# A change to a kernel

A Trainium2 kernel in raw Bass. Each change is traced through the code before it is run; then its result is given, and at the end why.

## The inputs

From the reference program:

~~~python
D_MODEL = 1024
BATCH = 1
SEQ = 256
DEPTH = 2
N_META = 16
CHUNK = 128
RET_HEADS = 8
RET_DK = D_MODEL // (2 * RET_HEADS)
RET_DV = 2 * RET_DK
SB_HEADS = 8
SB_DH = D_MODEL // (2 * SB_HEADS)
D_FF = ((8 * D_MODEL // 3 + 255) // 256) * 256
ROPE_BASE = 10000.0
EPS = 1e-6
COL_SIZES = [RET_HEADS * RET_DK, RET_HEADS * RET_DK, RET_HEADS * RET_DV, RET_HEADS * RET_DV,
             SB_HEADS * SB_DH, SB_HEADS * SB_DH, SB_HEADS * SB_DH, D_MODEL, D_MODEL]
D_IN = int(sum(COL_SIZES))
SPLITS = [int(s) for s in np.cumsum(COL_SIZES)[:-1]]
kernel_name = "hybrid_retention_stickbreaking_macaron"
_drawn_inputs = setup_inputs
def setup_inputs(seed: int = 0) -> dict:
    key = jax.random.key(seed)
    ks = jax.random.split(key, 20)
    f32 = jnp.float32
    def w(k, shape, fan_in):
        return jax.random.normal(k, shape, f32) * fan_in ** -0.5
    def gain(k, shape):
        return 1.0 + 0.01 * jax.random.normal(k, shape, f32)
    return {
        "x": jax.random.normal(ks[0], (BATCH, SEQ, D_MODEL), f32),
        "meta": jax.random.normal(ks[1], (N_META, D_MODEL), f32),
        "ffn1_norm": gain(ks[2], (DEPTH, D_MODEL)),
        "ffn1_w_gu": w(ks[3], (DEPTH, D_MODEL, 2 * D_FF), D_MODEL),
        "ffn1_w_down": w(ks[4], (DEPTH, D_FF, D_MODEL), D_FF),
        "mix_norm": gain(ks[5], (DEPTH, D_MODEL)),
        "w_in": w(ks[6], (DEPTH, D_MODEL, D_IN), D_MODEL),
        "ret_gn": gain(ks[7], (DEPTH, RET_HEADS * RET_DV)),
        "w_ret_proj": w(ks[8], (DEPTH, RET_HEADS * RET_DV, D_MODEL), RET_HEADS * RET_DV),
        "w_sb_proj": w(ks[9], (DEPTH, SB_HEADS * SB_DH, D_MODEL), SB_HEADS * SB_DH),
        "w_out": w(ks[10], (DEPTH, D_MODEL, D_MODEL), D_MODEL),
        "ffn2_norm": gain(ks[11], (DEPTH, D_MODEL)),
        "ffn2_w_gu": w(ks[12], (DEPTH, D_MODEL, 2 * D_FF), D_MODEL),
        "ffn2_w_down": w(ks[13], (DEPTH, D_FF, D_MODEL), D_FF),
        "final_norm": gain(ks[14], (D_MODEL,)),
    }
def setup_inputs(seed=0):
    import zlib
    import numpy as np
    out = dict(_drawn_inputs(seed))
    spreads = {}
    factors = {'ffn1_norm': 7.91, 'mix_norm': 5.114, 'ret_gn': 8.0, 'ffn2_norm': 8.0, 'final_norm': 5.756}
    for name, (base, spread) in spreads.items():
        noise = np.random.default_rng([zlib.crc32(name.encode()), seed]).standard_normal(out[name].shape)
        drawn = base * np.exp(spread * noise) if base else spread * noise
        out[name] = __import__('jax').numpy.asarray(drawn.astype(out[name].dtype))
    for name, factor in factors.items():
        out[name] = (out[name] * factor).astype(out[name].dtype)
    return out
~~~

## The kernel

This version passes the check below. Parts that the changes do not touch are left out, as marked.

~~~python
from contextlib import ExitStack
import concourse.bass as bass
import numpy as np
from concourse import mybir
F32 = mybir.dt.float32
F32R = mybir.dt.float32r
ALU = mybir.AluOpType
ACT = mybir.ActivationFunctionType
P = 128
D = 1024
DEPTH = 2
N_META = 16
SEQ = 256
T = N_META + SEQ
HEADS = 8
DK = 64
DV = 128
# ... lines 18 to 20 left out
FC = D_FF // P
ITERS = FC // 2
BLOCKS = 8
PIECE = BLOCKS * P
RING = 4
TOK = [(0, P), (P, P), (2 * P, T - 2 * P)]
TAIL, TAIL0 = T - 2 * P, 2 * P
TILES = TOK[:2]
SEG = [0, T]
SCORES = T + (T - P)
# ... lines 31 to 33 left out
U_Q, U_K, U_V, U_G, U_SK, U_SV, U_GB, U_Y = 0, 2, 4, 8, 12, 14, 22, 26
# ... lines 35 to 38 left out
Y_STEPS = [(j, kind, pr, half) for j, (kind, pr) in enumerate(Y_UNITS) for half in range(2 if kind == "r" else 1)]
Y_BANKS = [0, 2, 4]
S_Y = 2 * U_Y
# ... lines 42 to 49 left out
RET0, SB0 = 24, 37
# ... lines 51 to 64 left out
def trunk(nc, stream, h_in, gn_gains, tables, squares, h_out):
    with ExitStack() as ctx:
        def sb(name, shape, dt=F32):
            return ctx.enter_context(nc.sbuf_tensor(name, shape, dt))
        def sem(name):
            return ctx.enter_context(nc.semaphore(name))
# ... lines 71 to 78 left out
        gh = sb("gh", [P, FC, T], F32R)
        gl = sb("gl", [P, FC, T], F32R)
        RET_C, SB_C, MERGE_C = 0, 8, 12
# ... lines 82 to 84 left out
        rv = rv_gb[:, 0:2 * D].rearrange("p (i f) -> p i f", i=2)
        rg = sb("rg", [P, DC, T])
        sk = sb("sk", [P, 4 * T])
        rqz_tail = sb("rqz_tail", [P, 4, 2, TAIL])
        sqz_tail = sb("sqz_tail", [P, 4, 2, TAIL])
        rv_tail = sb("rv_tail", [P, P])
        sv_tail = sb("sv_tail", [P, P])
        weight_tail = sb("weight_tail", [P, P])
# ... lines 93 to 99 stand in the diff
        gb = rv_gb[:, :].rearrange("p (c t) -> p c t", t=T)
        table = sb("table", [P, C_TAIL + P])
        square = sb("square", [P, C_NEG])
        square_r = sb("square_r", [P, SQUARES], F32R)
# ... lines 104 to 114 left out
        dec = sb("dec", [P, SCORES])
        z_mask = sb("z_mask", [P, SCORES])
        ro = sb("ro", [P, T])
        rs, rr = gv[:, 0, :], gv[:, 1, :]
        ssq_hi, ssq_lo = gh[:, FC - 1, :], gl[:, FC - 1, :]
        rs_hi, rs_lo = gh[:, MERGE_C, :], gl[:, MERGE_C, :]
        r_cos, r_sin = scl[:, 0, :], scl[:, 1, :]
        rn = xg[:, 1, 0, :]
        hg = rg[:, :, 0:SEQ]
        out_tok = rv[:, :, :]
        last_squares = act
# ... lines 126 to 131 stand in the diff
        key_tail = ssq[:, :, :].rearrange("p a t -> p (a t)")[:, 0:4 * P]
        sa_tail, sp_tail = ms[:, 0:P], ms[:, P:2 * P]
        sp_tail_hi, sp_tail_lo = (g[:, MERGE_C + 1, 0:P] for g in (gh, gl))
        staged = rv_gb[:, 0:SQUARES - C_NEG]
        bank = ctx.enter_context(nc.psum_tensor("bank", [P, 8, 512], F32))
        cos, sin = table[:, C_COS:C_COS + T], table[:, C_SIN:C_SIN + T]
        ones, ident = (square[:, c:c + P] for c in (C_ONES, C_IDENT))
        ones_r, ident_r, neg_r, cum_r, allneg_r = (square_r[:, c:c + P] for c in (C_ONES, C_IDENT, C_NEG, C_CUM, C_ALL))
        neg_tail_r, cum_tail_r, last_r = (square_r[:, c:c + P] for c in (C_NEG_TAIL, C_CUM_TAIL, C_LAST))
        bank67 = bank[:, 6:8, :].rearrange("p b c -> p (b c)")
        def strided_pair(c, step, n):
# ... lines 143 to 148 stand in the diff
            return N_META if l == DEPTH - 1 else 0
        def pair_of(keys, c):
            return keys[:, c * T:(c + 2) * T].rearrange("p (c t) -> p c t", t=T)
        def all_pairs(x):
            return x[:, :].rearrange("p (c t) -> p c t", t=T)
        def stack_chunk(branch, hd):
            return RET_C + hd if branch == 0 else SB_C + hd if hd < 4 else MERGE_C + hd - 2
        def stacks(g, branch, unit, rows, parity):
            c0 = stack_chunk(branch, 4 * unit)
            return g[rows:rows + DK, c0:c0 + 4, 0:TAIL0].rearrange("p (c i) t -> p c i t", i=2)[:, :, parity, :]
        def keys_of(keys, unit, rows):
            return pair_of(keys, 2 * unit)[rows:rows + DK, :, 0:TAIL0]
        def tail_keys(keys):
            return keys[:, :].rearrange("p (c t) -> p c t", t=T)[:, :, TAIL0:T].unsqueeze(2).to_broadcast([P, 4, HEADS, TAIL])
        def first_kept(u, qf):
            return 0 if U_K <= u < U_G or U_SK <= u < U_SV + 2 else qf
# ... lines 165 to 180 left out
        raw_ready = [sem(f"raw_ready{i}") for i in range(RING)]
        hi_ready, lo_ready, piece_done = sem("hi_ready"), sem("lo_ready"), sem("piece_done")
        gn_gains_in, table_in, squares_in = sem("gn_gains_in"), sem("table_in"), sem("squares_in")
        raw_first, hi_first, lo_first, x_half = sem("raw_first"), sem("hi_first"), sem("lo_first"), sem("x_half")
        h_loaded = [sem(f"h_loaded{p}") for p in range(PAIRS)]
        pads_ready, masks_ready, out_stored = sem("pads_ready"), sem("masks_ready"), sem("out_stored")
        gained, last_half, last_sq, last_sum, sums_done = (sem("gained"), sem("last_half"), sem("last_sq"),
                                                           sem("last_sum"), sem("sums_done"))
        turned, tok_ms, tok_rms, tok_r, out_ready = (sem("turned"), sem("tok_ms"), sem("tok_rms"), sem("tok_r"),
                                                     sem("out_ready"))
        out_halves = sem("out_halves")
        h_new, xh_ready, x_ready = sem("h_new"), sem("xh_ready"), sem("x_ready")
        sq_ready, ssq_added, ssq_joined, ssq_hi_ready, ssq_split, ssum_done = sem("sq_ready"), sem("ssq_added"), sem("ssq_joined"), sem("ssq_hi_ready"), sem("ssq_split"), sem("ssum_done")
        ms_ready, rms_ready, r_ready = sem("ms_ready"), sem("rms_ready"), sem("r_ready")
        gate_scaled, gate_act, up_gated = sem("gate_scaled"), sem("gate_act"), sem("up_gated")
        g_val, gh_ready, g_ready = sem("g_val"), sem("gh_ready"), sem("g_ready")
        unit_evicted, swapped, rot_cos, rot_sin, rotated = sem("unit_evicted"), sem("swapped"), sem("rot_cos"), sem("rot_sin"), sem("rotated")
        r_rotary, v_summed = sem("r_rotary"), sem("v_summed")
        v_turned, v_ready, rg_ready, sig_ready = sem("v_turned"), sem("v_ready"), sem("rg_ready"), sem("sig_ready")
        ret_scores, ret_decayed, ret_o, ro_ready = sem("ret_scores"), sem("ret_decayed"), sem("ret_o"), sem("ro_ready")
        rs_ready, rs_split, ret_var = sem("rs_ready"), sem("rs_split"), sem("ret_var")
# ... lines 202 to 207 stand in the diff
                                                                        sem("ret_tail_o"), sem("ro_tail_ready"))
        z_tail_done, sa_tail_step, sp_tail_made, sp_tail_ready = (sem("z_tail_done"), sem("sa_tail_step"),
                                                                  sem("sp_tail_made"), sem("sp_tail_ready"))
        cum_tail_done, pa_tail_ready, sbo_tail_done, so_tail_ready = (sem("cum_tail_done"), sem("pa_tail_ready"),
                                                                      sem("sbo_tail_done"), sem("so_tail_ready"))
        key_tail_ready = sem("key_tail_ready")
        rv_tail_ready, sv_tail_ready, sums_tail_ready = sem("rv_tail_ready"), sem("sv_tail_ready"), sem("sums_tail_ready")
        ret_o_joined, sbo_joined, sa_joined = sem("ret_o_joined"), sem("sbo_joined"), sem("sa_joined")
        q_hi, q_ready, k_hi, k_lo, k_stacked = sem("q_hi"), sem("q_ready"), sem("k_hi"), sem("k_lo"), sem("k_stacked")
        rq_tail_in, sq_tail_in = sem("rq_tail_in"), sem("sq_tail_in")
        y_merged, yh_ready, y_ready = sem("y_merged"), sem("yh_ready"), sem("y_ready")
        block = ctx.enter_context(nc.Block())
        @block.sync
        def _(sp_):
# ... lines 222 to 252 left out
        def _(pool):
# ... lines 254 to 257 left out
            def add_squares(rnd, p):
# ... lines 259 to 261 left out
                pool.tensor_tensor(ssq[:, :, :], ssq[:, :, :], squares_home(rnd, p), ALU.add).then_inc(ssq_added, 1)
            def layer(l):
                for i in range(3):
# ... lines 265 to 269 left out
                    pool.tensor_tensor(ssq[:, 0, :], ssq[:, 0, :], ssq[:, 1, :], ALU.add).then_inc(ssq_joined, 1)
            def place_keys(keys):
                pool.tensor_copy(key_tail.rearrange("p (c h t) -> p c h t", c=4, h=HEADS), tail_keys(keys)).then_inc(key_tail_ready, 1)
            def place_tail_queries(dst, queries, placed):
                pool.wait_ge(pads_ready, 3)
                for i, f0 in enumerate((0, DK)):
                    mm = pool.tensor_copy(dst[f0:f0 + DK, :, i, :], all_pairs(queries)[f0:f0 + DK, :, TAIL0:T])
                mm.then_inc(placed, 1)
# ... lines 278 to 294 left out
            for i, part in enumerate((ssq[:, 1, :], sqh[:, 0, :], sqh[:, 1, :])):
# ... lines 296 to 298 left out
                pool.tensor_tensor(ssq[:, 0, N_META:T], ssq[:, 0, N_META:T], part[:, N_META:T], ALU.add).then_inc(ssq_added, 1)
        @block.scalar
        def _(eng):
            def raw_count(n, slot):
                return (n - slot) * (16 // RING) + 16
            def split_hi(n, slot, first=False):
                if not first:
                    eng.wait_ge(piece_done, n - (RING - 1))
                eng.wait_ge(raw_ready[slot], raw_count(n, slot))
                eng.activation(w_hi[:, slot, :], raw[:, slot, :], ACT.Copy).then_inc(hi_ready, 1)
            def hi_of_h(rnd, p, q0):
                for c in (2 * p, 2 * p + 1):
                    eng.activation(xh[:, c, q0:T], h[:, c, q0:T], ACT.Copy, scale=gain[:, rnd, c:c + 1]).then_inc(xh_ready, 1)
# ... lines 312 to 329 left out
            def squares_hi(rnd, q0):
                eng.wait_ge(ssq_joined, rnd + 1)
                eng.activation(ssq_hi[:, q0:T], ssq[:, 0, q0:T], ACT.Copy).then_inc(ssq_hi_ready, 1)
# ... lines 333 to 335 left out
            def ffn(l, f):
# ... lines 337 to 344 left out
                def hidden_hi(it):
                    eng.wait_ge(g_val, fi * ITERS + it + 1)
                    eng.activation(gh[:, bass.ds(it * 2, 2), q0:T], gv[:, :, q0:T], ACT.Copy).then_inc(gh_ready, 1)
# ... lines 348 to 363 left out
                for q in range(QUADS):
                    for c in range(ITERS):
                        s = GU + q * ITERS + c
                        if c >= ITERS - 2:
# ... lines 368 to 373 stand in the diff
                for s in range(MIX):
                    if s >= S_OUT and s % 2:
                        take_h(l * 3 + 2, (s - S_OUT) // 2, qf)
                    split_hi(base + (s + RING), (FFN + s) % RING)
# ... lines 378 to 384 left out
                    if s % 2 and u < U_V:
# ... lines 386 to 388 left out
                        for q in range(4):
                            a, b = 32 * q, 32 * (q ^ 1)
                            eng.activation(crossed[u % 2][b:b + 32, :, q0:T], bank[a:a + 32, unit_banks(u):unit_banks(u) + 2, q0:T],
                                           ACT.Copy).then_inc(swapped, 1)
# ... lines 393 to 400 stand in the diff
                        eng.wait_ge(unit_evicted, evicted(l, u))
                        c = 2 * (u - U_G)
                        eng.activation(rg[:, c:c + 2, qf:T], scl[:, :, qf:T], ACT.Silu).then_inc(rg_ready, 1)
                    if s == RET_TAIL + 2:
                        eng.wait_ge(ret_tail_o, l + 1)
                        eng.activation(ro_tail[:, :], bank[:, 5, P:2 * P], ACT.Copy).then_inc(ro_tail_ready, 1)
                    if s == RET0:
                        eng.preload_act_table_set("natural_log_exp_and_others")
                    if s == SB_TAIL:
# ... lines 410 to 412 left out
                        eng.activation(sa_tail, sa_tail, ACT.Exp, scale=-1.0).then_inc(sa_tail_step, 1)
                        eng.wait_ge(sa_tail_step, 3 * l + 2)
                        eng.activation(sa_tail, sa_tail, ACT.Ln, bias=1.0).then_inc(sa_tail_step, 1)
                    if s == SB_TAIL + 2:
                        eng.wait_ge(sums_tail_ready, l + 1)
                        eng.activation(weight_tail[:, :], bank[:, 7, 0:P], ACT.Exp).then_inc(pa_tail_ready, 1)
                    if s == SB_TAIL + 3:
                        eng.wait_ge(sbo_tail_done, l + 1)
                        eng.activation(so_tail[:, :], bank[:, 7, 2 * P:3 * P], ACT.Copy).then_inc(so_tail_ready, 1)
                    hd = (s - RET0 - 3) // 2
                    if (s - RET0) % 2 == 1 and 0 <= hd < HEADS:
                        eng.wait_ge(gated, l * HEADS + (hd + 1))
                        eng.activation(gh[:, RET_C + hd, qf:T], rn[:, qf:T], ACT.Copy).then_inc(rh_ready, 1)
                    hd = (s - RET0 - 1) // 2
                    if (s - RET0) % 2 == 1 and 0 <= hd < HEADS:
                        eng.wait_ge(ret_o_joined, l * HEADS + (hd + 1))
                        eng.activation(ro[:, qf:T], bank[:, 5, qf:T], ACT.Copy).then_inc(ro_ready, 1)
# ... lines 430 to 432 left out
                    if (s - RET0) % 2 == 0 and 0 <= hd < HEADS:
# ... lines 434 to 436 left out
                        eng.activation(rr[:, qf:T], rr[:, qf:T], ACT.Exp, scale=-0.5).then_inc(rr_ready, 1)
                    hd = (s - SB0) // 2
                    if (s - SB0) % 2 == 0 and 0 <= hd < HEADS:
                        eng.wait_ge(z_done, l * HEADS + (hd + 1))
                        eng.activation(sa[:, qf:], bank[:, 6, qf:SCORES], ACT.Abs).then_inc(sa_step, 1)
                        eng.wait_ge(sa_step, l * 3 * HEADS + (3 * hd + 1))
                        eng.activation(sa[:, qf:], sa[:, qf:], ACT.Exp, scale=-1.0).then_inc(sa_step, 1)
                        eng.wait_ge(sa_step, l * 3 * HEADS + (3 * hd + 2))
# ... lines 445 to 463 stand in the diff
                            eng.wait_ge(unit_evicted, evicted(l, unit))
                            eng.activation(gate[:, 2 * k:2 * k + 2, qf:T], gate[:, 2 * k:2 * k + 2, qf:T],
                                           ACT.Sigmoid).then_inc(sig_ready, 1)
                    if S_Y <= s < S_OUT and Y_STEPS[s - S_Y][1] == "s":
                        k = Y_STEPS[s - S_Y][2]
                        eng.wait_ge(y_merged, l * PAIRS + (k + 1))
                        c = MERGE_C + 2 * k
                        eng.activation(gh[:, c:c + 2, qf:T], ga[:, 2 * k:2 * k + 2, qf:T], ACT.Copy).then_inc(yh_ready, 1)
                    if s == S_OUT - 1:
                        eng.preload_act_table_set("sqrt_and_others")
                    for branch, keys, queries in ((0, rk, sk), (1, sk, rk)):
                        for unit in range(2):
                            if s == K_HI[branch][unit]:
# ... lines 477 to 480 left out
                                for i, f0 in enumerate((0, DK)):
                                    eng.activation(stacks(gh, branch, unit, f0, i), keys_of(keys, unit, f0), ACT.Copy).then_inc(k_hi, 1)
                            if s == K_HI_TURNED[branch][unit]:
                                for i, f0 in enumerate((0, DK)):
                                    eng.activation(stacks(gl, branch, unit, DK - f0, i), keys_of(keys, unit, f0),
                                                   ACT.Copy).then_inc(k_stacked, 1)
                            if s == K_LO_TURNED[branch][unit]:
                                eng.wait_ge(k_lo, l * 8 + 4 * branch + 2 * (unit + 1))
                                for i, f0 in enumerate((0, DK)):
                                    eng.activation(stacks(gh, branch, unit, DK - f0, i), stacks(gl, branch, unit, f0, i).bitcast(F32),
                                                   ACT.Copy).then_inc(k_stacked, 1)
                            if s == Q_HI[branch][unit]:
# ... lines 493 to 497 left out
                                for i, f0 in enumerate((0, DK)):
                                    eng.activation(qs[f0:f0 + DK, 2 * unit:2 * unit + 2, i, qf:T],
                                                   pair_of(queries, 2 * unit)[f0:f0 + DK, :, qf:T], ACT.Copy).then_inc(q_hi, 1)
# ... lines 501 to 509 left out
            eng.activation(w_hi[:, 0, 0:HALF], raw[:, 0, 0:HALF], ACT.Copy).then_inc(hi_first, 1)
# ... lines 511 to 513 left out
            eng.activation(w_hi[:, 0, HALF:], raw[:, 0, HALF:], ACT.Copy).then_inc(hi_ready, 1)
            eng.wait_ge(h_loaded[1], 16)
            hi_of_h(0, 1, 0)
            split_hi(1, 1, first=True)
# ... lines 518 to 521 left out
            split_hi(2, 2, first=True)
            squares_of_h(0, 0, 0)
            squares_of_h(0, 1, 0)
            split_hi(3, 3, first=True)
# ... lines 526 to 531 left out
            for i in range(2):
                eng.wait_ge(tok_r, 1)
                eng.wait_ge(turned, 3 + i)
                eng.activation(out_tok[:, i, 4 * P:], bank[:, 2 * i + 1, :], ACT.Copy, scale=ms[:, i:i + 1]).then_inc(out_halves, 1)
# ... lines 536 to 538 left out
        def _(eng):
            def split_lo(n, slot):
                eng.wait_ge(hi_ready, n + 1)
                eng.tensor_tensor(w_lo[:, slot, :], raw[:, slot, :], w_hi[:, slot, :].bitcast(F32),
                                  ALU.subtract).then_inc(lo_ready, 1)
            def lo_of_chunk(rnd, c, q0, done):
                eng.wait_ge(xh_ready, rnd * DC + (c + 1))
                eng.scalar_tensor_tensor(xl[:, c, q0:T], h[:, c, q0:T], gain[:, rnd, c:c + 1], xh[:, c, q0:T].bitcast(F32),
                                         ALU.mult, ALU.subtract).then_inc(done, 1)
# ... lines 548 to 580 left out
            def constants_in():
# ... lines 582 to 586 left out
                for c in (0, T):
                    mm = eng.tensor_copy(z_mask[:, c:c + P], staged[:, 0:P])
# ... lines 589 to 647 left out
            def mixer(l):
# ... lines 649 to 658 left out
                def rotate(k):
# ... lines 660 to 665 left out
                    eng.tensor_tensor(dst[:, :, q0:T], uk[:, :, q0:T], tk[:, :, q0:T], ALU.add).then_inc(rotated, 1)
                for s in range(MIX):
# ... lines 668 to 691 left out
                    if (s - RET0) % 2 == 0 and 0 <= hd < HEADS:
                        eng.wait_ge(rh_ready, l * HEADS + (hd + 1))
                        eng.tensor_tensor(gl[:, RET_C + hd, qf:T], rn[:, qf:T], gh[:, RET_C + hd, qf:T].bitcast(F32),
                                          ALU.subtract).then_inc(ret_ready, 1)
                    hd = (s - RET0 - 2) // 2
                    if (s - RET0) % 2 == 0 and 0 <= hd < HEADS:
                        eng.wait_ge(rs_ready, l * 2 * HEADS + 2 * (hd + 1))
                        eng.tensor_tensor(rs_lo[:, qf:T], rs[:, qf:T], rs_hi[:, qf:T].bitcast(F32), ALU.subtract).then_inc(rs_split, 1)
                    if s == SB_TAIL + 1:
                        eng.wait_ge(sa_tail_step, 3 * l + 3)
                        for whole_or_hi in (sp_tail, sp_tail_hi):
                            eng.scalar_tensor_tensor(whole_or_hi, bank[:, 7, 0:P], 0.0, sa_tail, ALU.max, ALU.add).then_inc(sp_tail_made, 1)
                        eng.wait_ge(sp_tail_made, 2 * l + 2)
                        eng.tensor_tensor(sp_tail_lo, sp_tail, sp_tail_hi.bitcast(F32), ALU.subtract).then_inc(sp_tail_ready, 1)
                    if s == SB_TAIL + 2:
# ... lines 707 to 712 stand in the diff
                        eng.tensor_tensor(sa[3 * P // 4:P, SCORES - TAIL:], sa[3 * P // 4:P, SCORES - TAIL:],
                                          sums_tail[3 * P // 4:P, TAIL * hd:TAIL * hd + TAIL], ALU.add).then_inc(sa_joined, 1)
                        eng.wait_ge(sa_joined, l * HEADS + (hd + 1))
                        for whole_or_hi in (sp, sp_hi):
                            eng.scalar_tensor_tensor(whole_or_hi[:, qf:], bank[:, 6, qf:SCORES], 0.0, sa[:, qf:],
                                                     ALU.max, ALU.add).then_inc(sp_made, 1)
                        eng.wait_ge(sp_made, l * 2 * HEADS + 2 * (hd + 1))
                        eng.tensor_tensor(sp_lo[:, qf:], sp[:, qf:], sp_hi[:, qf:].bitcast(F32), ALU.subtract).then_inc(sp_ready, 1)
                    hd = (s - SB0 - 4) // 2
                    if (s - SB0) % 2 == 0 and 0 <= hd < HEADS:
                        eng.wait_ge(sbh_ready, l * HEADS + (hd + 1))
                        c, f0 = SB_C + hd // 2, DK * (hd % 2)
                        eng.tensor_tensor(gl[f0:f0 + DK, c, qf:T], bank[f0:f0 + DK, 7, qf:T],
                                          gh[f0:f0 + DK, c, qf:T].bitcast(F32), ALU.subtract).then_inc(sb_ready, 1)
# ... lines 727 to 733 left out
                    def merged_lo(k):
                        c = MERGE_C + 2 * k
                        eng.wait_ge(yh_ready, l * PAIRS + (k + 1))
                        eng.tensor_tensor(gl[:, c:c + 2, qf:T], ga[:, 2 * k:2 * k + 2, qf:T],
                                          gh[:, c:c + 2, qf:T].bitcast(F32), ALU.subtract).then_inc(y_ready, 1)
# ... lines 739 to 741 left out
                    if s % 2 and u < U_Y:
# ... lines 743 to 747 left out
                        elif u < U_SK or U_SV <= u < U_SV + 2:
# ... lines 749 to 754 left out
                            if u == U_SV:
                                eng.wait_ge(rg_ready, l * PAIRS + PAIRS)
                            if u == U_SV + 1:
# ... lines 758 to 760 left out
                            else:
# ... lines 762 to 765 left out
                                else:
                                    if u == U_SV:
                                        eng.wait_ge(pads_ready, 4)
                                    c = 2 * (u - U_SV)
                                    for i, f0 in enumerate((0, DK)):
                                        eng.tensor_tensor(sv_cols[f0:f0 + DK, c:c + 2, i, :], bank[f0:f0 + DK, b:b + 2, TAIL0:T],
                                                          r[f0:f0 + DK, TAIL0:T].unsqueeze(1).to_broadcast([DK, 2, TAIL]), ALU.mult)
                                eng.tensor_tensor(scl[:, :, 0:TAIL0], bank[:, b:b + 2, 0:TAIL0],
                                                  r[:, 0:TAIL0].unsqueeze(1).to_broadcast([P, 2, TAIL0]), ALU.mult).then_inc(unit_evicted, 1)
                        elif u in U_SQ:
# ... lines 776 to 778 left out
                            eng.scalar_tensor_tensor(pair_of(rk, 2 * U_SQ.index(u))[:, :, q0:T], res, DK ** -0.5, rb,
                                                     ALU.mult, ALU.mult).then_inc(unit_evicted, 1)
                        elif u < U_SV:
# ... lines 782 to 788 left out
                    if S_Y <= s < S_OUT and Y_STEPS[s - S_Y][1] == "s":
                        j, _, k, _ = Y_STEPS[s - S_Y]
# ... lines 791 to 795 left out
                        eng.tensor_tensor(ga[:, c:c + 2, qf:T], ga[:, c:c + 2, qf:T], gb[:, c:c + 2, qf:T],
                                          ALU.add).then_inc(y_merged, 1)
# ... lines 798 to 803 left out
                    if (s - RET0) % 2 == 1 and 0 <= hd < HEADS:
# ... lines 805 to 807 left out
                        eng.tensor_tensor(bank[:, 5, TAIL0:T], bank[:, 5, TAIL0:T], ro_tail[:, TAIL * hd:TAIL * hd + TAIL],
                                          ALU.add).then_inc(ret_o_joined, 1)
                    hd = (s - SB0 - 3) // 2
                    if (s - SB0) % 2 == 1 and 0 <= hd < HEADS:
                        if hd == 0:
                            eng.wait_ge(so_tail_ready, l + 1)
# ... lines 814 to 820 stand in the diff
                                eng.wait_ge(k_hi, l * 8 + 4 * branch + 2 * (unit + 1))
                                for i, f0 in enumerate((0, DK)):
                                    eng.tensor_tensor(stacks(gl, branch, unit, f0, i), keys_of(keys, unit, f0),
                                                      stacks(gh, branch, unit, f0, i).bitcast(F32), ALU.subtract).then_inc(k_lo, 1)
                            if s == Q_LO[branch][unit]:
                                eng.wait_ge(q_hi, l * 8 + 4 * branch + 2 * (unit + 1))
                                for i, f0 in enumerate((0, DK)):
                                    eng.tensor_tensor(qs[DK - f0:2 * DK - f0, 2 * unit:2 * unit + 2, i, qf:T],
                                                      pair_of(queries, 2 * unit)[f0:f0 + DK, :, qf:T],
                                                      qs[f0:f0 + DK, 2 * unit:2 * unit + 2, i, qf:T].bitcast(F32),
# ... lines 831 to 842 stand in the diff
                        eng.wait_ge(v_summed, l * 5 + (k + 1))
                        eng.scalar_tensor_tensor(rv[:, 0:2, 256 * k:256 * k + 256].rearrange("p i (m f) -> p i m f", m=2),
                                                 vsum[:, 0:2, :].unsqueeze(3).to_broadcast([P, 2, 2, P]), -1.0 / DV, turned,
                                                 ALU.mult, ALU.add).then_inc(v_ready, 1)
                        if k == 3:
                            eng.wait_ge(v_summed, l * 5 + 5)
                            eng.scalar_tensor_tensor(rv_tail[:, :], vsum[:, 2, 0:1].to_broadcast([P, P]), -1.0 / DV,
                                                     bank[:, 5, 3 * P:4 * P], ALU.mult, ALU.add).then_inc(rv_tail_ready, 1)
                    hd = (s - RET0) // 2
                    if (s - RET0) % 2 == 0 and 0 <= hd < HEADS:
# ... lines 853 to 857 left out
                        eng.tensor_tensor(dec[:, T:SCORES], bank[:, 4, T:SCORES], table[:, c:c + T - P], ALU.mult).then_inc(ret_decayed, 1)
# ... lines 859 to 868 left out
            eng.tensor_tensor(w_lo[:, 0, 0:HALF], raw[:, 0, 0:HALF], w_hi[:, 0, 0:HALF].bitcast(F32),
                              ALU.subtract).then_inc(lo_first, 1)
# ... lines 871 to 874 left out
            eng.tensor_tensor(w_lo[:, 0, HALF:], raw[:, 0, HALF:], w_hi[:, 0, HALF:].bitcast(F32),
                              ALU.subtract).then_inc(lo_ready, 1)
# ... lines 877 to 887 left out
            eng.tensor_scalar(ms[:, 0:2], bank[:, 4, 0:2], 1.0 / DC, EPS, ALU.mult, ALU.add).then_inc(tok_ms, 1)
# ... lines 889 to 895 left out
        def _(pe):
# ... lines 897 to 899 left out
            def in_passes(n, blocks, turns, waits):
                for part, bs, wait in waits:
                    wait()
                    for b in bs:
                        hi, lo, out, first, last = blocks[b]
                        wh, wl = w_hi[:, n, b * P:(b + 1) * P], w_lo[:, n, b * P:(b + 1) * P]
                        if part == "hi hi":
                            mm = pe.matmul(out, wh, hi, start=first, stop=False)
                        elif part == "lo hi":
                            mm = pe.matmul(out, wl, hi, start=False, stop=False)
                        else:
                            mm = pe.matmul(out, wh, lo, start=False, stop=last)
                mm.then_inc(piece_done, 1)
            def first_pieces(b):
# ... lines 914 to 926 left out
                low, high = range(4), range(4, BLOCKS)
                in_passes(0, k_half(xh, xl, 0, b, 0), None,
                          [("hi hi", low, first_hi), ("lo hi", low, lambda: pe.wait_ge(lo_first, 1)), ("hi lo", low, lambda: x_lo(0)),
# ... lines 930 to 934 left out
            def use(n, slot, blocks, before=None):
                pe.wait_ge(lo_ready, n + 1)
                for b, (hi, lo, out, first, last) in enumerate(blocks):
# ... lines 938 to 943 left out
                    mm = pe.matmul(out, wl, hi, start=False, stop=last)
# ... lines 945 to 1021 left out
            def last_piece(n, slot, q0):
                pe.wait_ge(lo_ready, n + 1)
                for m in range(2):
                    for k in range(4):
# ... lines 1026 to 1030 left out
                        mm = pe.matmul(out, wl, hi, start=False, stop=(k == 3))
# ... lines 1032 to 1035 left out
            def turn_rows(i, half):
                pe.wait_ge(gained, 4 * half + 4)
                for c in range(4 * half, 4 * half + 4):
                    mm = pe.transpose(bank[:, 2 * i + half, P * (c % 4):P * (c % 4) + P], hg[:, c, P * i:P * i + P], ident)
                mm.then_inc(turned, 1)
            def turn_values(b, cols):
                for m in range(2):
                    for j, (t0, _) in enumerate(TILES):
                        mm = pe.transpose(bank[:, b, 256 * j + P * m:256 * j + P * m + P], scl[:, m, t0:t0 + P], ident)
                if cols is not None:
                    mm = pe.transpose(bank[:, b + 1, 3 * P:4 * P], cols, ident)
                mm.then_inc(v_turned, 1)
            def mixer(l):
# ... lines 1049 to 1053 left out
                def subtract_sums(hd):
                    pe.wait_ge(sp_ready, l * HEADS + (hd + 1))
                    for part in (sp_hi, sp_lo):
                        pe.matmul(bank[:, 6, qf:SCORES], cum_r, part[:, qf:], start=False, stop=True, skip_group_check=True)
                        mm = pe.matmul(bank[:, 6, P:T], allneg_r, part[:, T:SCORES], start=False, stop=True, skip_group_check=True)
                    mm.then_inc(cum_done, 1)
                def scores(b, branch, hd):
                    chunk = stack_chunk(branch, hd)
                    for i, (t0, _) in enumerate(TILES):
                        q = max(t0, qf)
                        c = SEG[i] + q - t0
                        for g in (gh, gl):
                            mm = pe.matmul(bank[:, b, c:c + T - q], g[:, chunk, t0:t0 + P], qs[:, hd // 2, hd % 2, q:T],
                                           start=((branch == 0 or hd < KEPT_MASKS) and i == 0 and g is gh), stop=True, skip_group_check=True)
                    return mm
                def tail_scores(b, queries):
                    for c in range(4):
                        mm = pe.matmul(bank[:, b, 2 * TAIL * c:2 * TAIL * (c + 1)].rearrange("p (i q) -> p i q", i=2),
                                       key_tail[:, P * c:P * (c + 1)], queries[:, c, :, :], start=(c == 0), stop=True, skip_group_check=True)
                    return mm
                first_unit(rnd, lambda half, before: piece(half, k_half(xh, xl, half, unit_banks(0), qf), before), False)
                for s in range(2, MIX):
# ... lines 1076 to 1082 left out
                    hd = (s - SB0 - 2) // 2
                    if (s - SB0) % 2 == 0 and 0 <= hd < HEADS:
                        before[3] = lambda hd=hd: subtract_sums(hd)
                    if s < S_Y:
                        if s % 2 == 0 and u < 4:
                            pass
                        elif s % 2 == 0 and u < U_V + 2:
                            pe.wait_ge(rot_cos, l * U_V + (u - 1))
                        elif s % 2 == 0:
# ... lines 1092 to 1094 left out
                    elif s < S_OUT:
# ... lines 1096 to 1102 left out
                        if kind == "r":
                            piece(s, k_half(gh, gl, half, Y_BANKS[j % 3], qf, c0=RET_C), before)
                        else:
                            piece(s, k_half(gh, gl, 0, Y_BANKS[j % 3], qf, halves=1, c0=SB_C), before)
                    else:
# ... lines 1108 to 1110 left out
                        blocks = k_half(gh, gl, half, OUT_BANKS[p], qf, c0=MERGE_C)
# ... lines 1112 to 1116 left out
                    for u0, cnt, first, b, cols in ((U_V, 4, 0, 4, rv_cols[:, :, :].rearrange("p h t -> p (h t)")),
                                                    (U_SV, 2, 4, 6, sv_cols[:, :, :, :].rearrange("p c i t -> p (c i t)"))):
                        k = s // 2 - 1 - u0
                        if s % 2 == 0 and 0 <= k < cnt:
# ... lines 1121 to 1133 stand in the diff
                        pe.wait_ge(rv_tail_ready, l + 1)
                        pe.matmul(bank[:, 5, P:2 * P], rv_tail[:, :], weight_tail[:, :], start=True, stop=True).then_inc(ret_tail_o, 1)
                    hd = (s - RET0 - 1) // 2
                    if (s - RET0) % 2 == 1 and 0 <= hd < HEADS:
# ... lines 1138 to 1142 left out
                        for i, (t0, _) in enumerate(TILES):
                            q = max(t0, qf)
                            c = SEG[i] + q - t0
                            mm = pe.matmul(bank[:, 5, q:T], rv[:, i, hd * DV:(hd + 1) * DV],
                                           dec[:, c:c + T - q], start=(i == 0), stop=(i == 1))
                        mm.then_inc(ret_o, 1)
# ... lines 1149 to 1154 left out
                    if (s - RET0) % 2 == 0 and 0 <= hd < HEADS:
                        if hd == 0:
                            pe.wait_ge(masks_ready, 2)
                            pe.wait_ge(k_stacked, l * 16 + 8)
                            pe.wait_ge(q_ready, l * 8 + 4)
# ... lines 1160 to 1182 stand in the diff
                        mm = scores(6, 1, hd)
                        if hd < KEPT_MASKS:
                            mm = pe.matmul(strided_pair(0, T, P), ident_r[:, :],
                                           neg_r[:, :].unsqueeze(1).to_broadcast([P, 2, P]),
                                           start=False, stop=True, skip_group_check=True)
                        mm.then_inc(z_done, 1)
# ... lines 1189 to 1195 stand in the diff
                    if s == SB_TAIL + 1:
                        pe.wait_ge(sp_tail_ready, l + 1)
                        for part in (sp_tail_hi, sp_tail_lo):
                            pe.matmul(bank[:, 7, 0:P], cum_tail_r, part, start=False, stop=True, skip_group_check=True)
                            mm = pe.matmul(bank[:, 7, P:2 * P], last_r, part, start=False, stop=True, skip_group_check=True)
                        mm.then_inc(cum_tail_done, 1)
# ... lines 1202 to 1211 left out
            for k, part in enumerate((last_squares[:, 0, :], ssq[:, 0, :], last_squares[:, 1, :])):
# ... lines 1213 to 1216 left out
                for i, t in enumerate(OUT_TOK):
                    mm = pe.matmul(bank[:, 4, i:i + 1], part[:, t:t + P], ones[:, 0:1], start=(k == 0 and i == 0),
                                   stop=True, skip_group_check=True)
            mm.then_inc(sums_done, 1)
            turn_rows(0, 1)
            turn_rows(1, 1)
def piece_stream(a):
    pieces = []
    def k_halves(w, c0, cols, halves=2):
        for half in range(halves):
            part = w[half * 4 * P:(half + 1) * 4 * P, c0:c0 + cols]
            pieces.append(part.reshape(4, P, cols).transpose(1, 0, 2).reshape(P, PIECE))
    def ffn(gu, down):
# ... lines 1230 to 1232 left out
        for q in range(QUADS):
            for c in range(ITERS - 2):
                part = down[c * 2 * P:(c + 1) * 2 * P, q * 4 * P:(q + 1) * 4 * P]
                pieces.append(part.reshape(2, P, 4, P).transpose(1, 2, 0, 3).reshape(P, PIECE))
            for half in range(2):
                part = down[(FC - 4) * P:, (q * 4 + half * 2) * P:(q * 4 + half * 2 + 2) * P]
                pieces.append(part.reshape(4, P, 2 * P).transpose(1, 0, 2).reshape(P, PIECE))
# ... lines 1240 to 1252 left out
def constants():
    f = np.float32
    row = np.arange(P)
    freq = f(10000.0) ** (-np.arange(0, DK, 2, dtype=f) / f(DK))
    angle = (np.arange(T, dtype=f)[None, :] * freq[row % 32][:, None]).astype(f)
    sign = np.where(row % DK < DK // 2, -1.0, 1.0)[:, None]
    tables = [np.cos(angle), sign * np.sin(angle)]
    for hd in range(HEADS):
        log_gamma = np.log(1.0 - 2.0 ** (-5.0 - hd))
        diff = np.arange(T)[None, :] - row[:, None]
        tables.append(np.where(diff >= 0, np.exp(log_gamma * np.maximum(diff, 0)), 0.0) * DK ** -0.5)
    key, query = row[:, None], row[None, :]
    same_head = key // TAIL == query // TAIL
    log_gammas = np.log(1.0 - 2.0 ** (-5.0 - row // TAIL))[:, None]
# ... lines 1267 to 1293 left out
~~~

## The check

Each version is built for the chip and then run in the instruction-level simulator with its race detector on. The run must end, and the outputs must be finite and agree with the reference within bounds. A version can fail by a data race, a semaphore race, a deadlock, NaN or inf, wrong values, a read of memory that it has not written, or a refusal by the build. The simulator fills memory that was never written with NaN and refuses most reads of bytes that still belong to an earlier tile.

## Change 1, to the kernel above

~~~diff
--- before.py
+++ after.py
@@ -93,7 +93,8 @@
         sums_tail = sb("sums_tail", [P, P])
         ro_tail = sb("ro_tail", [P, P])
         so_tail = sb("so_tail", [P, P])
-        sv = sb("sv", [P, 2, D // 2])
+        sv_parts = sb("sv_parts", [P, 2, HEADS, 2, DK], F32R)
+        so_low = sb("so_low", [P, T])
         rv_cols = sb("rv_cols", [P, HEADS, TAIL])
         sv_cols = sb("sv_cols", [P, HEADS // 2, 2, TAIL])
         ga = rg
@@ -126,6 +127,7 @@
         sa = ssq[:, :, :].rearrange("p a t -> p (a t)")[:, 0:SCORES]
         sp = sqh[:, :, :].rearrange("p a t -> p (a t)")[:, 0:SCORES]
         sp_hi, sp_lo = (g[:, FC - 2:FC, :].rearrange("p a t -> p (a t)")[:, 0:SCORES] for g in (gh, gl))
+        pa_hi, pa_lo = (g[:, MERGE_C + 6:MERGE_C + 8, :].rearrange("p c t -> p (c t)")[:, 0:SCORES] for g in (gh, gl))
         pa = xg[:, 0, :, :].rearrange("p a t -> p (a t)")[:, 0:SCORES]
         crossed = [act[:, :, :], sqh[:, :, :]]
         upright = [gv[:, :, :], xg[:, 0, :, :]]
@@ -143,6 +145,10 @@
             return bank67[:, c:c + 2 * step].rearrange("p (i q) -> p i q", i=2)[:, :, 0:n]
         def twice(ap, q0):
             return ap[:, q0:T].unsqueeze(1).to_broadcast([P, 2, T - q0])
+        def value_part(k, m, low):
+            return sv_parts[:, :, 4 * k + m:4 * k + 4:2, 1 - m if low else m, :]
+        def turned_values(m):
+            return bank[:, 6, :].rearrange("p (i h f) -> p i h f", i=2, f=DK)[:, :, m:4:2, :]
         def pair(n, q0):
             return bank[:, n:n + 2, q0:T]
         def first_query(l):
@@ -202,6 +208,8 @@
         ln_ready, rr_ready, rn_ready, gated, rh_ready, ret_ready = (sem("ln_ready"), sem("rr_ready"), sem("rn_ready"),
                                                                   sem("gated"), sem("rh_ready"), sem("ret_ready"))
         z_masked, z_done, sa_step, sp_made, sp_ready = sem("z_masked"), sem("z_done"), sem("sa_step"), sem("sp_made"), sem("sp_ready")
+        sv_hi, sv_split, pa_hi_ready, pa_split = sem("sv_hi"), sem("sv_split"), sem("pa_hi_ready"), sem("pa_split")
+        so_low_ready, so_added = sem("so_low_ready"), sem("so_added")
         cum_done, pa_ready = sem("cum_done"), sem("pa_ready")
         sbo_done, sbh_ready, sb_ready = sem("sbo_done"), sem("sbh_ready"), sem("sb_ready")
         ret_tail_scores, ret_tail_decayed, ret_tail_o, ro_tail_ready = (sem("ret_tail_scores"), sem("ret_tail_decayed"),
@@ -368,6 +376,10 @@
                             take_h(l * 3 + 2 * f + 1, 2 * q + c - (ITERS - 2), q0, final=last)
                         if not last or s + RING < FFN:
                             split_hi(base + (s + RING), (off + s) % RING)
+            def rounded_output(l, hd, qf):
+                f0 = DK * (hd % 2)
+                eng.wait_ge(sbo_joined, l * HEADS + (hd + 1))
+                eng.activation(gh[f0:f0 + DK, SB_C + hd // 2, qf:T], bank[f0:f0 + DK, 7, qf:T], ACT.Copy).then_inc(sbh_ready, 1)
             def mixer(l):
                 base = l * PER_LAYER + FFN
                 qf = first_query(l)
@@ -393,8 +405,8 @@
                     k = s // 2 - 1 - U_SV
                     if s % 2 == 0 and 0 <= k < 2:
                         eng.wait_ge(v_turned, l * 6 + (4 + k + 1))
-                        eng.activation(sv[:, 0:2, 256 * k:256 * k + 256],
-                                       bank[:, 6, :].rearrange("p (i f) -> p i f", i=2), ACT.Copy).then_inc(v_ready, 1)
+                        for m in range(2):
+                            eng.activation(value_part(k, m, False), turned_values(m), ACT.Copy).then_inc(sv_hi, 1)
                         if k:
                             eng.activation(sv_tail[:, :], bank[:, 7, 3 * P:4 * P], ACT.Copy).then_inc(sv_tail_ready, 1)
                     if s % 2 and U_G <= u < U_SK:
@@ -445,19 +457,23 @@
                         eng.activation(sa[:, qf:], sa[:, qf:], ACT.Ln, bias=1.0).then_inc(sa_step, 1)
                     hd = (s - SB0 - 3) // 2
                     if (s - SB0) % 2 == 1 and 0 <= hd < HEADS:
-                        eng.wait_ge(sbo_joined, l * HEADS + (hd + 1))
                         f0 = DK * (hd % 2)
-                        eng.activation(gh[f0:f0 + DK, SB_C + hd // 2, qf:T], bank[f0:f0 + DK, 7, qf:T],
-                                       ACT.Copy).then_inc(sbh_ready, 1)
+                        eng.wait_ge(sbo_done, l * HEADS + (hd + 1))
+                        eng.activation(so_low[f0:f0 + DK, qf:T], bank[DK - f0:2 * DK - f0, 7, qf:T], ACT.Copy).then_inc(so_low_ready, 1)
                     hd = (s - SB0 - 1) // 2
                     if (s - SB0) % 2 == 1 and 0 <= hd < HEADS:
                         eng.wait_ge(cum_done, l * HEADS + (hd + 1))
                         eng.activation(pa[:, qf:], bank[:, 6, qf:SCORES], ACT.Exp).then_inc(pa_ready, 1)
+                        eng.activation(pa_hi[:, qf:], bank[:, 6, qf:SCORES], ACT.Exp).then_inc(pa_hi_ready, 1)
                         if KEPT_MASKS - 1 <= hd < HEADS - 1:
                             if hd == KEPT_MASKS - 1:
                                 eng.wait_ge(masks_ready, 4)
                             eng.wait_ge(pa_ready, l * HEADS + (hd + 1))
+                            eng.wait_ge(pa_hi_ready, l * HEADS + (hd + 1))
                             eng.activation(bank[:, 6, qf:SCORES], z_mask[:, qf:], ACT.Copy).then_inc(z_masked, 1)
+                    hd = (s - SB0 - 3) // 2
+                    if (s - SB0) % 2 == 1 and 0 <= hd < HEADS:
+                        rounded_output(l, hd, qf)
                     k = s - (SB0 + 2 * HEADS)
                     if 0 <= k < PAIRS:
                         for gate, unit in ((ga, U_GA[k]), (gb, U_GB + k)):
@@ -707,6 +723,10 @@
                         eng.wait_ge(cum_tail_done, l + 1)
                         eng.tensor_copy(sums_tail[3 * P // 4:P, :], bank[3 * P // 4:P, 7, P:2 * P]).then_inc(sums_tail_ready, 1)
                         eng.wait_ge(sums_tail_ready, l + 1)
+                    hd = (s - SB0 - 3) // 2
+                    if (s - SB0) % 2 == 1 and 0 <= hd < HEADS:
+                        eng.wait_ge(pa_hi_ready, l * HEADS + (hd + 1))
+                        eng.tensor_tensor(pa_lo[:, qf:], pa[:, qf:], pa_hi[:, qf:].bitcast(F32), ALU.subtract).then_inc(pa_split, 1)
                     hd = (s - SB0 - 1) // 2
                     if (s - SB0) % 2 == 1 and 0 <= hd < HEADS:
                         eng.wait_ge(sa_step, l * 3 * HEADS + 3 * (hd + 1))
@@ -814,7 +834,8 @@
                         eng.wait_ge(sbo_done, l * HEADS + (hd + 1))
                         f0 = DK * (hd % 2)
                         eng.tensor_tensor(bank[f0:f0 + DK, 7, TAIL0:T], bank[f0:f0 + DK, 7, TAIL0:T],
-                                          so_tail[f0:f0 + DK, TAIL * hd:TAIL * hd + TAIL], ALU.add).then_inc(sbo_joined, 1)
+                                          so_tail[f0:f0 + DK, TAIL * hd:TAIL * hd + TAIL],
+                                          ALU.add).then_inc(so_added, 1)
                     for branch, keys, queries in ((0, rk, sk), (1, sk, rk)):
                         for unit in range(2):
                             if s == K_LO[branch][unit]:
@@ -831,12 +852,25 @@
                                                       ALU.subtract).then_inc(q_ready, 1)
                     for n in [] if s == MIX - 2 else [s - 1, s] if s == MIX - 1 else [s]:
                         split_lo(base + (n + RING), (FFN + n) % RING)
+                    hd = (s - SB0 - 3) // 2
+                    if (s - SB0) % 2 == 1 and 0 <= hd < HEADS:
+                        f0 = DK * (hd % 2)
+                        eng.wait_ge(so_added, l * HEADS + (hd + 1))
+                        eng.wait_ge(so_low_ready, l * HEADS + (hd + 1))
+                        eng.tensor_tensor(bank[f0:f0 + DK, 7, qf:T], bank[f0:f0 + DK, 7, qf:T], so_low[f0:f0 + DK, qf:T],
+                                          ALU.add).then_inc(sbo_joined, 1)
+                    k = s // 2 - 1 - U_SV
+                    if s % 2 == 0 and 0 <= k < 2:
+                        eng.wait_ge(sv_hi, 4 * l + 2 * k + 2)
+                        for m in range(2):
+                            eng.tensor_tensor(value_part(k, m, True), turned_values(m), value_part(k, m, False).bitcast(F32),
+                                              ALU.subtract).then_inc(sv_split, 1)
                     k = s // 2 - 1 - U_V
                     if s % 2 == 0 and 0 <= k < 4:
                         turned = bank[:, 4, :].rearrange("p (i m f) -> p i m f", i=2, m=2)
                         eng.wait_ge(v_turned, l * 6 + (k + 1))
                         if k:
-                            eng.wait_ge(v_ready, l * 6 + k)
+                            eng.wait_ge(v_ready, l * 4 + k)
                         eng.tensor_reduce(vsum[:, 0:2, :], turned, mybir.AxisListType.X, ALU.add).then_inc(v_summed, 1)
                         if k == 3:
                             eng.tensor_reduce(vsum[:, 2, 0:1], bank[:, 5, 3 * P:4 * P], mybir.AxisListType.X, ALU.add).then_inc(v_summed, 1)
@@ -1121,13 +1155,15 @@
                             if s == 2 * U_V + 2:
                                 pe.wait_ge(squares_in, 32)
                             pe.wait_ge(unit_evicted, evicted(l, u0 + k))
-                            if k:
-                                pe.wait_ge(v_ready, l * 6 + first + k)
+                            if k and first:
+                                pe.wait_ge(sv_split, 4 * l + 2)
+                            elif k:
+                                pe.wait_ge(v_ready, l * 4 + k)
                             turn_values(b, cols if k == cnt - 1 else None)
                     if s == RET_TAIL:
                         pe.wait_ge(rq_tail_in, l + 1)
                         pe.wait_ge(key_tail_ready, 2 * l + 1)
-                        pe.wait_ge(v_ready, l * 6 + 4)
+                        pe.wait_ge(v_ready, l * 4 + 4)
                         tail_scores(5, rqz_tail).then_inc(ret_tail_scores, 1)
                     if s == RET_TAIL + 2:
                         pe.wait_ge(ret_tail_decayed, l + 1)
@@ -1160,23 +1196,24 @@
                         scores(4, 0, hd).then_inc(ret_scores, 1)
                     hd = (s - SB0 - 3) // 2
                     if (s - SB0) % 2 == 1 and 0 <= hd < HEADS:
-                        pe.wait_ge(pa_ready, l * HEADS + (hd + 1))
+                        pe.wait_ge(pa_split, l * HEADS + (hd + 1))
                         if hd:
                             pe.wait_ge(sb_ready, l * HEADS + hd)
                         else:
                             pe.wait_ge(so_tail_ready, l + 1)
-                        for i, (t0, _) in enumerate(TILES):
-                            q = max(t0, qf)
-                            c = SEG[i] + q - t0
-                            mm = pe.matmul(bank[:, 7, q:T], sv[:, i, hd // 2 * P:(hd // 2 + 1) * P],
-                                           pa[:, c:c + T - q], start=(i == 0), stop=(i == 1))
+                        for part in (pa_hi, pa_lo):
+                            for i, (t0, _) in enumerate(TILES):
+                                q = max(t0, qf)
+                                c = SEG[i] + q - t0
+                                mm = pe.matmul(bank[:, 7, q:T], sv_parts[:, i, hd, :, :].rearrange("p a f -> p (a f)"),
+                                               part[:, c:c + T - q], start=(part is pa_hi and i == 0), stop=(part is pa_lo and i == 1))
                         mm.then_inc(sbo_done, 1)
                     hd = (s - SB0) // 2
                     if (s - SB0) % 2 == 0 and 0 <= hd < HEADS:
                         if hd >= KEPT_MASKS:
                             pe.wait_ge(z_masked, l * (HEADS - KEPT_MASKS) + (hd - KEPT_MASKS + 1))
                         elif hd:
-                            pe.wait_ge(pa_ready, l * HEADS + hd)
+                            pe.wait_ge(pa_hi_ready, l * HEADS + hd)
                         if hd % 4 == 0:
                             pe.wait_ge(k_stacked, l * 16 + 14 + hd // 2)
                             pe.wait_ge(q_ready, l * 8 + 6 + hd // 2)
@@ -1189,7 +1226,7 @@
                     if s == SB_TAIL:
                         pe.wait_ge(sq_tail_in, l + 1)
                         pe.wait_ge(key_tail_ready, 2 * l + 2)
-                        pe.wait_ge(v_ready, l * 6 + 6)
+                        pe.wait_ge(sv_split, 4 * l + 4)
                         tail_scores(7, sqz_tail)
                         pe.matmul(bank[:, 7, 0:P], ident_r[:, :], neg_tail_r, start=False, stop=True,
                                   skip_group_check=True).then_inc(z_tail_done, 1)
~~~

### Trace

1. Hunks in order.
- `sv` becomes `sv_parts` [P,2,8,2,64] F32R; `so_low` [P,T] is new.
- `pa_hi`, `pa_lo` are views of gh/gl chunks 18 and 19.
- `value_part` and `turned_values` are new views.
- Six semaphores are new: `sv_hi`, `sv_split`, `pa_hi_ready`, `pa_split`, `so_low_ready`, `so_added`.
- ScalarE: `rounded_output` is split out; value copies become two per unit; `so_low` copies half of bank 7; there is a second Exp into `pa_hi`.
- VectorE: `pa_lo`, the rename to `so_added`, a join add, the value low parts, and `v_ready` counted in fours.
- PE: `v_ready` and `sv_split` waits, four matmuls per head into bank 7, a `pa_hi_ready` wait, and an `sv_split` wait at `SB_TAIL`.

2. Do chunks 18 and 19 collide with anything live? D_FF is 2816, so FC is 22. Branch 0 stacks use 0..7. Branch 1 stacks use 8..11, then 12+hd-2 = 14..17. `rs_hi` is 12, `sp_tail_hi` is 13, `sp_hi` is 20 and 21. The one other writer in the mixer that reaches chunks 18 and 19 is `gh[:, c:c+2]` with c = 12+2k, where k=3 gives 18 and 19. That write waits `y_merged` of k=3, which follows "s" pieces contracting all of SB_C, hence the eighth head's `sb_ready`. Every PE read of `pa_hi` and `pa_lo` lies before that. The exact waits of the merge are in omitted lines, but the data chain demands them.

3. Layout of values. `turn_values` puts tile j, chunk m at 256j+128m, so a bank row is i(2) × h(4) × f(64). `turned_values(0)` takes h 0 and 2, `turned_values(1)` takes 1 and 3, shape [P,2,2,64]. `value_part(k, m, False)` takes heads 4k+m and 4k+m+2, slot m; low takes slot 1-m. For k=0, m=1: heads 1 and 3, high slot 1, low slot 0. For k=1, m=0: heads 4 and 6, high slot 0, low slot 1. All 16 slots are written per tile. For head hd the stationary is slots 0 then 1, so output rows 64·(hd%2) hold the high product and the other 64 rows the low product. `so_low` reads `DK-f0:2*DK-f0` into f0, and the join adds it to rows f0. The head sum is complete for both parities.

4. Value semaphores. `sv_hi` gains 2 per unit, 4 per layer; VectorE waits 4l+2k+2: 2, 4, then 6, 8. `sv_split` reaches 4l+2 after unit 0, and PE waits exactly that before refilling bank 6 (`first` is 4 there). `SB_TAIL` waits 4l+4. Could that wait come after `scores(6, 1, 0)`? VectorE produces `sums_tail` at SB_TAIL+2 and uses it for head 0 at SB0+1, so SB_TAIL precedes SB0 and the wait covers bank 6. `v_ready` now comes only from VectorE, four per layer: PE waits l*4+k and l*4+4, VectorE l*4+k. An unseen wait in old units cannot be judged.

5. Does `pa_lo` read finished data? ScalarE issues Exp into `pa`, then into `pa_hi`; VectorE waits only `pa_hi_ready`. The Trainium skill's PSUM page states the ScalarE queue is strict FIFO, and the later Exp's increment comes with its completion, behind the earlier one. The two Exps read the same PSUM bytes, so the difference is the rounding residue.

6. Overwrite of `pa` by head hd+1. VectorE at step SB0+2hd+3 issues `pa_lo` for hd first, then makes `sp_ready` for hd+1. PE's `subtract_sums(hd+1)` waits that, at step SB0+2hd+4, after its own four matmuls of hd at SB0+2hd+3. ScalarE's next Exp waits that `cum_done`. For hd=0: pa_lo at 40, matmuls at 40, cum at 41, then Exp. So `pa`, `pa_hi` and `pa_lo` are all free. Bank 6 is refilled only after `pa_hi_ready`, or after the mask copy that waits both Exps.

7. Could the reordering deadlock? Head 0, step 40:
- VectorE does `pa_lo`, needing ScalarE step 38.
- PE runs piece 40, then the matmuls on `pa_split`.
- ScalarE runs `split_hi` after piece 40, then `so_low` on `sbo_done`, then waits `cum_done` 2.
- VectorE meanwhile makes `sp` for head 1 near its step start, without a new ScalarE result of step 40, so PE step 41 proceeds.
- VectorE's `so_added` needs `sbo_done`; `split_lo` needs the early `split_hi`; the join needs `so_low_ready`, issued before the `cum_done` wait.
- ScalarE then runs `rounded_output` on `sbo_joined`.

Head 3 (46) repeats this, with the mask copy waiting on Exps already issued. Head 7 (54) has no next Exp; `rounded_output` precedes the Sigmoid. An "s" merge at step 54 or before is impossible, since `sb_ready` 8 comes at 55. No cycle closes.

8. Bank 7 sharing. After `sbo_done`, ScalarE reads rows 64..127 (head 0) while VectorE's `so_added` reads and writes rows 0..63, unordered. Is this a conflict? The Trainium skill (PSUM page) places collisions per bank and 32-partition quadrant; here quadrants 2,3 face 0,1, swapped for odd heads. The join waits `so_added` and `so_low_ready`; the rounded copy waits the join; `sb_ready` waits that; the next PE write waits `sb_ready`. The bytes stay disjoint throughout.

9. `so_low` reuse: rows f0 are rewritten two heads later, after ScalarE has waited the `sbo_joined` that follows the read. The columns read, qf:T, are those written.

10. Matmul flags and types. Only the hi pass with i=0 has `start`, columns qf:T; later passes accumulate, (lo, 1) stops. Both operands are F32R, written by engines as F32R. Ranges for l=1: 16..272 reads c=16..272, and 128..272 reads 272..416 = SCORES. All lie in written columns.

11. Operand rules. `value_part` has three free dims, within the three 3-D patterns of tensor_tensor. `pa` and `pa_hi` both start at partition 0; each VectorE add has one PSUM input. Partition shift by ScalarE starts at 0 or 64. Growth is 4096+1088 = 5184 bytes per partition; the total cannot be formed from the printed lines.

12. Weighing. No fault survives. The riskiest new access is the concurrent bank 7 use by ScalarE and VectorE, closed by `bank[DK - f0:2 * DK - f0, 7, qf:T]` against rows `f0:f0 + DK`, different quadrants. Remaining doubt: an unseen `v_ready` wait and space. The expectation is that the version will pass.

Verdict before the run: it passes the check (chance of passing: 80 in 100).

### Result

The version passed the check. It also gave the right result on a Trainium2 chip.

## Why change 1 passed

A near version failed with a data race:

~~~text
PsumBankConflict: PSUM bank conflict (core 0): PE WRITE(bank) and the earlier Activation READ(bank) both use PSUM bank 6, partitions 0-31, and nothing orders them: the earlier instruction is Activation instruction #265 and engine PE is only synchronized with Activation instructions through #264.
Prior Instruction I-696 : ACT Activation out=[dt.float32r@gh_set+4896:[[5984, 128], [1, 416]]] in=[dt.float32@bank_set+3072:[[4096, 128], [1, 416]], 0, 1, 0] func=ActivationFunctionType.Exp  update:S[pa_hi_ready]++1
[cut]
~~~

From that version to this one:

~~~diff
--- before.py
+++ after.py
@@ -1214,5 +1214,5 @@
                             pe.wait_ge(z_masked, l * (HEADS - KEPT_MASKS) + (hd - KEPT_MASKS + 1))
                         elif hd:
-                            pe.wait_ge(pa_ready, l * HEADS + hd)
+                            pe.wait_ge(pa_hi_ready, l * HEADS + hd)
                         if hd % 4 == 0:
                             pe.wait_ge(k_stacked, l * 16 + 14 + hd // 2)
~~~

The tightest spot is PSUM bank 6 between one head's exponentials and the next head's scores. The change makes ScalarE read that bank twice: Exp into `pa`, then Exp into `pa_hi`. `scores(6, 1, hd)` then overwrites the bank. For `0 < hd < KEPT_MASKS` only `pe.wait_ge(pa_hi_ready, l * HEADS + hd)` holds PE back, and it counts the second read. Later heads go through `z_masked`, whose mask copy waits `pa_ready` and `pa_hi_ready`.

PE's wait on `pa_split` does not help here. Scores of head 1 come at step 39, but head 0's value matmuls wait `pa_split` only at step 40.

The near version waits `pa_ready` there. Its message names Activation #265, which writes `gh` from element 4896 = 18 · 272, 416 columns, and updates `pa_hi_ready`: the second Exp, in layer 0, since `qf` is 0. PE is synchronized only through #264, likely the first Exp. The PE write is likely the next head's first score matmul. In the old kernel `pa_ready` was enough, because the one Exp was the bank's last reader before the refill.

The deciding rule, from the message and the Trainium skill's PSUM page: two engines' accesses to one bank and quadrant need an order.

The trace in hindsight. The forecast was right. Step 6 decided it: bank 6 "is refilled only after `pa_hi_ready`, or after the mask copy that waits both Exps", the very line in which the near version differs. Step 12 ranked bank 7 as the riskiest access; the near run shows bank 6 breaking, and the passing run shows that the disjoint quadrants of step 8 hold. The result settles the doubts over an unseen `v_ready` wait (steps 4 and 12), the space behind the 5184 added bytes (step 11), and the four-dimensional operands. Steps 2, 4 and 7 lean partly on left-out lines: the merge waits, the value of `SB_TAIL`, and `KEPT_MASKS`. Step 5 infers completion order from the FIFO statement; the message's "only synchronized with Activation instructions through" fits that cumulative reading.

To carry over. When a change adds a second reader of a PSUM bank on the same engine, check that the waits guarding the next write to that bank count the last reader, not only the first. A later wait on the same engine does not cover an earlier refill.
